# A change to a kernel

A Trainium2 kernel in raw Bass. Each change is traced through the code before it is run; then its result is given, and at the end why.

## The inputs

From the reference program:

~~~python
D_MODEL = 1024
BATCH = 1
SEQ = 1024
DEPTH = 1
CHUNK = 64
POOL_WIDTH = 1024
POOL_WINDOWS = (2, 4, 8, 16)
POOL_GROUPS = len(POOL_WINDOWS)
POOL_GROUP_WIDTH = POOL_WIDTH // POOL_GROUPS
HGRN_WIDTH = 1024
HGRN_EXPAND = 128
HGRN_HEADS = HGRN_WIDTH // HGRN_EXPAND
HGRN_HEAD_V = HGRN_WIDTH // HGRN_HEADS
MIX_WIDTH = POOL_WIDTH + HGRN_WIDTH
IN_WIDTH = 2 * POOL_WIDTH + 4 * HGRN_WIDTH
EPS = 1e-6
MIX_WIDTH_2 = D_MODEL
HEAD_DIM = 64
ATTN_WIDTH = MIX_WIDTH_2 // 2
ATTN_HEADS = ATTN_WIDTH // HEAD_DIM
SGU_WIDTH = MIX_WIDTH_2 - ATTN_WIDTH
SGU_GROUP_DIM = 64
SGU_GROUPS = SGU_WIDTH // SGU_GROUP_DIM
SGU_CHUNK = 128
DILATED_PATTERNS = ((128, 1), (512, 4), (2048, 16))
BLOCK_Q = 128
ROPE_THETA = 500000.0
ROT_DIM = HEAD_DIM // 4
ROT_HALF = ROT_DIM // 2
D_FF = ((8 * D_MODEL // 3 + 255) // 256) * 256
IN_PROJ_WIDTH = 3 * ATTN_WIDTH + 2 * SGU_WIDTH
RMS_EPS = 1e-6
LN_EPS = 1e-5
_drawn_inputs = setup_inputs
def setup_inputs(seed=0):
    out = dict(first_inputs(seed))
    for name, value in second_inputs(seed + 1).items():
        if name != "x":
            out[name + "_2"] = value
    return out
def setup_inputs(seed=0):
    import zlib
    import numpy as np
    out = dict(_drawn_inputs(seed))
    spreads = {}
    factors = {'ada_b': 3.178,
     'pool_scale': 12.975,
     'hgrn_norm_w': 10.055,
     'sgu_ln_gain_2': 6.401,
     'sgu_ln_bias_2': 35.819}
    for name, (base, spread) in spreads.items():
        noise = np.random.default_rng([zlib.crc32(name.encode()), seed]).standard_normal(out[name].shape)
        drawn = base * np.exp(spread * noise) if base else spread * noise
        out[name] = __import__('jax').numpy.asarray(drawn.astype(out[name].dtype))
    for name, factor in factors.items():
        out[name] = (out[name] * factor).astype(out[name].dtype)
    return out
~~~

## The kernel

This version passes the check below. Parts that the changes do not touch are left out, as marked.

~~~python
import math
from contextlib import ExitStack
import numpy as np
import concourse.bass as bass
import concourse.mybir as mybir
F32 = mybir.dt.float32
F32R = mybir.dt.float32r
I32 = mybir.dt.int32
ACT = mybir.ActivationFunctionType
ALU = mybir.AluOpType
AX = mybir.AxisListType
P = 128
D = 1024
S = 1024
KT = D // P
NT = S // P
HALF = 512
# ... lines 18 to 24 left out
DH = 64
AH = 8
ATT = 512
ROT = 8
SGU_G = 8
D_FF = 2816
FT = D_FF // P
EPS = 1e-6
# ... lines 33 to 38 left out
NEG = -1e30
VEC = [("c", 8), ("ada_b", 24), ("norm_pre_w", 8), ("pool_scale", 8), ("hgrn_lower_bounds", 8),
       ("hgrn_norm_w", 1), ("pre_mix_norm_2", 8), ("attn_out_norm_2", 4), ("sgu_out_norm_2", 4),
       ("pre_ffn_norm_2", 8), ("sgu_b_spatial_2", 8)]
VROW, VROWS = {}, 0
for _name, _n in VEC:
    VROW[_name] = VROWS
    VROWS += _n
U_HGRN = 0
U_POOL = U_HGRN + 4 * HEADS
U_OUT = U_POOL + 4 * GROUPS
U_IN2 = U_OUT + 16
U_OUT2 = U_IN2 + 20
U_GU = U_OUT2 + 8
U_DOWN = U_GU + 2 * FT
UNITS = U_DOWN + FT
RAW = 4
TASKS = 13
SPAN_TASK = [4, 5, 6, 8, 9, 10, 11]
# ... lines 58 to 64 stand in the diff
        def sb(name, shape, dt=F32):
            return ctx.enter_context(nc.sbuf_tensor(name, shape, dt))
        def sem(name):
            return ctx.enter_context(nc.semaphore(name))
        h_hi = sb("h_hi", [P, KT, S], F32R)
        h_lo = sb("h_lo", [P, KT, S], F32R)
        w_raw = sb("w_raw", [P, RAW, 1024])
        w_hi = sb("w_hi", [P, 2, 1024], F32R)
        w_lo = sb("w_lo", [P, 2, 1024], F32R)
        arena = sb("arena", [P, 27 * PAGE])
        ident = sb("ident", [P, P])
        ones = sb("ones", [P, P])
        cols = sb("cols", [P, VROWS])
        lvl_mask = sb("lvl_mask", [P, NL, 64], I32)
        st = sb("st", [P, 160])
        psum = ctx.enter_context(nc.psum_tensor("psum", [P, 8, HALF], F32))
        def page(i, n=1):
            return arena[:, i * PAGE:(i + n) * PAGE]
        def tiles(i, n=NT):
            return page(i, n).rearrange("p (t c) -> p t c", c=PAGE)
        def two_banks(slot):
            return psum[:, 2 * slot:2 * slot + 2, :].rearrange("p b n -> p (b n)")
        def col(name, i=0, n=1):
            return cols[:, VROW[name] + i:VROW[name] + i + n]
# ... lines 89 to 94 left out
        ss = st[:, 56:72]
        ms = st[:, 72:80]
        rstd = st[:, 80:88]
        end_decay = st[:, 88:96]
        mean = st[:, 96:104]
# ... lines 100 to 102 left out
        sums = st[:, 128:136]
# ... lines 104 to 116 left out
        S_A, S_B = 22, 24
# ... lines 118 to 124 left out
        vs_b, u_b, v_b, q_b, k_b = [page(4 * i, 4).rearrange("p (t c) -> p t c", c=ATT) for i in range(5)]
        SPAT, SPAT_T = 20, 21
        ROPE = page(22)
        ROPE_T = [page(23)[:, 0:512], page(23)[:, 512:1024], page(26)[:, 0:512]]
        JUNK3 = page(26)[:, 512:1024]
# ... lines 130 to 133 left out
        att_o = q_b
# ... lines 135 to 148 left out
        ss_done, ms_done, sqrt_done, rstd_done = sem("ss_done"), sem("ms_done"), sem("sqrt_done"), sem("rstd_done")
        xn_done, tr_full, hi_done, lo_tmp, lo_done = (sem("xn_done"), sem("tr_full"), sem("hi_done"),
                                                      sem("lo_tmp"), sem("lo_done"))
# ... lines 152 to 169 left out
        in2_free, in2_full, lnrow_in, spat_in, bias_in, freq_in = (
            sem("in2_free"), sem("in2_full"), sem("lnrow_in"), sem("spat_in"), sem("bias_in"), sem("freq_in"))
        gelu_done, mean_done, var_done, lnorm = sem("gelu_done"), sem("mean_done"), sem("var_done"), sem("lnorm")
        tril_done, spat_full, spat_tr, sgu_full, sgu_done = (sem("tril_done"), sem("spat_full"), sem("spat_tr"),
                                                             sem("sgu_full"), sem("sgu_done"))
        rope_step, trig_done, rope_done = sem("rope_step"), sem("trig_done"), sem("rope_done")
        s_full, s_moved, max_done, p_done, pt_full, pt_done, pv_full, den_done, ao_done = (
            sem("s_full"), sem("s_moved"), sem("max_done"), sem("p_done"), sem("pt_full"), sem("pt_done"),
            sem("pv_full"), sem("den_done"), sem("ao_done"))
        gate_silu, act_done, out_sent, mixn_done = sem("gate_silu"), sem("act_done"), sem("out_sent"), sem("mixn_done")
        ln2_done = sem("ln2_done")
# ... lines 181 to 186 left out
        def _(sp):
            for name, n in VEC:
                r = VROW[name]
                src = ap[name]
                src = src[0] if len(src.shape) > 2 else src
                if name == "sgu_b_spatial_2":
                    flat = src
                else:
                    flat = src.rearrange("a (r c) -> (a r) c", c=P)
# ... lines 196 to 200 left out
            for k in range(KT):
# ... lines 202 to 211 left out
            def load(s, dst, src):
                sp.dma_start(dst, src).then_inc(raw_in[s], 16)
            for s, c in enumerate((C_F, C_GH, C_V, C_Q)):
                load(s, slot_fm(s), w_in_fm[c])
            with sp.Fori(1, HEADS) as h:
                for s, c in enumerate((C_F, C_GH, C_V, C_Q)):
# ... lines 218 to 231 left out
            for b, blk in enumerate(IN2_BLOCKS):
# ... lines 233 to 239 left out
            for t in range(NT):
                sp.wait_ge(tr_full, 32)
# ... lines 242 to 260 left out
        def _(pool):
            unit_scale = ones[:].rearrange("p (a n) -> p a n", a=1).to_broadcast([P, KT, P])
# ... lines 263 to 281 left out
        def _(pe):
            def fm_half(c, out, half):
                o = out[:, half * HALF:(half + 1) * HALF]
                for k in range(KT):
                    wh = w_hi[:, c, k * P:(k + 1) * P]
                    wl = w_lo[:, c, k * P:(k + 1) * P]
                    xh = h_hi[:, k, half * HALF:(half + 1) * HALF]
                    xl = h_lo[:, k, half * HALF:(half + 1) * HALF]
                    pe.matmul(o, wh, xh, start=(k == 0), stop=False)
                    pe.matmul(o, wh, xl, start=False, stop=False)
                    mm = pe.matmul(o, wl, xh, start=False, stop=(k == KT - 1))
                return mm
            def fm_unit(c, out):
                fm_half(c, out, 0)
                return fm_half(c, out, 1)
            def tm_rows(c, kk, k, t, start, stop):
                xh = h_hi[:, k, t * P:(t + 1) * P]
                xl = h_lo[:, k, t * P:(t + 1) * P]
                wh = w_hi[:, c, kk * HALF:(kk + 1) * HALF]
                wl = w_lo[:, c, kk * HALF:(kk + 1) * HALF]
# ... lines 302 to 314 stand in the diff
            pe.wait_ge(const_in, 32)
            pe.transpose(psum[:, 4, 0:VROWS], arena[0:VROWS, JUNK0 * PAGE:JUNK0 * PAGE + P], ident[0:VROWS, 0:VROWS]).then_inc(vec_t, 1)
            pe.wait_ge(ada_acc, KT)
            pe.wait_ge(ones_set, 1)
            acc = page(ACC, 3)
            for f in range(16):
                mm = pe.matmul(psum[:, 5, f:f + 1], acc[:, f * P:(f + 1) * P], ones[:, 0:1], start=True, stop=True)
            mm.then_inc(mod_mm, 1)
            pe.wait_ge(row_in, 32)
            for n in range(2):
                pe.matmul(psum[:, n, :], ones[:], acc[:, 2 * D + n * HALF:2 * D + (n + 1) * HALF], start=True, stop=False)
                mm = pe.matmul(psum[:, n, :], ones[0:1, :], arena[0:1, ADAB * PAGE + n * HALF:ADAB * PAGE + (n + 1) * HALF],
                               start=False, stop=True)
            mm.then_inc(mod_mm, 1)
# ... lines 329 to 332 left out
            pe.wait_ge(hi_done, 8)
            pe.wait_ge(lo_done, 8)
# ... lines 335 to 338 left out
            def blocks128(x, i):
                return x[:, i * P:(i + 1) * P]
            def task_t0(h):
                pe.wait_ge(vt_done, h + 1)
                if not (type(h) is int and h == 0):
                    pe.wait_ge(ln_done, h)
                for i in range(NT):
                    mm = pe.transpose(blocks128(two_banks(2), i), blocks128(page(B_VT), i), ident[:])
                mm.then_inc(task_full, 1)
            def task_t1(h):
                pe.wait_ge(kdec_done, h + 1)
                if not (type(h) is int and h == 0):
                    pe.wait_ge(o1_done, h)
                for i in range(NT):
                    mm = pe.transpose(blocks128(two_banks(3), i), blocks128(page(B_KDT), i), ident[:])
                mm.then_inc(task_full, 1)
            def task_diag(h):
# ... lines 356 to 358 left out
                for i in range(NT):
                    mm = pe.matmul(blocks128(two_banks(2), i), blocks128(page(B_K), i), blocks128(page(B_Q), i), start=True, stop=True)
                mm.then_inc(task_full, 1)
            def task_span(h, j):
# ... lines 363 to 366 left out
                for i in range(NT):
                    mm = pe.matmul(blocks128(two_banks(SPAN_SLOT[j]), i), blocks128(page(B_KL + j % 2), i),
                                   blocks128(page(B_D[j % 3]), i), start=True, stop=True)
                mm.then_inc(task_full, 1)
            def task_u(h):
                pe.wait_ge(pick_done, NL * h + 2)
                pe.wait_ge(kd_done, h + 1)
                for i in range(NT - 1):
                    mm = pe.matmul(blocks128(two_banks(2), i), blocks128(KD, i), blocks128(V, i), start=True, stop=True)
                mm.then_inc(task_full, 1)
            def task_o(h):
# ... lines 378 to 380 left out
                for i in range(NT):
                    mm = pe.matmul(blocks128(two_banks(3), i), blocks128(V, i), blocks128(ATTN, i), start=True, stop=(i == 0))
                    if i:
                        mm = pe.matmul(blocks128(two_banks(3), i), blocks128(SST, i - 1), blocks128(page(B_QE), i), start=False, stop=True)
                mm.then_inc(task_full, 1)
            def task_ms(h):
                pe.wait_ge(sq_done, h + 1)
                for half in range(2):
                    mm = pe.matmul(psum[:, 4 + half, :], ones[:], page(B_SQ)[:, half * HALF:(half + 1) * HALF], start=True, stop=True)
                mm.then_inc(task_full, 1)
            def head(h, z):
                first = type(h) is int and h == 0
# ... lines 393 to 438 left out
            def pool_mix(g):
# ... lines 440 to 442 left out
                for dt in range(2):
# ... lines 444 to 447 left out
                    for half in range(2):
                        for c in range(2):
                            mm = pe.matmul(psum[:, 4 + 2 * dt + half, :], pw[:, c, dt * P:(dt + 1) * P],
# ... lines 451 to 504 left out
            pe.wait_ge(hi_done, 16)
            pe.wait_ge(lo_done, 16)
            def tm_block(u, first, on_last, free):
                for j in range(4):
                    pe.wait_ge(w_ready, u + (j + 1))
                    for kk in range(2):
                        k = 2 * j + kk
                        for t in range(NT):
                            if k == 0 and free is not None:
                                free(t)
                            mm = tm_rows(j % 2, kk, k, t, k == 0, k == KT - 1)
                            if k == KT - 1 and t < NT - 1:
# ... lines 517 to 519 left out
            with pe.Fori(1, 5) as b:
                tm_block(4 * b + U_IN2, False, in2_full, lambda t: pe.wait_ge(in2_free, 8 * b + (t - 7)))
            pe.wait_ge(in2_free, 40)
            pe.wait_ge(tril_done, 1)
            for g in range(SGU_G):
                mm = pe.transpose(blocks128(two_banks(0), g), blocks128(page(SPAT), g), ident[:])
            mm.then_inc(spat_full, 1)
            pe.wait_ge(rope_done, 2)
            transposes(2, lambda t, k: (q_b, k_b)[k // 4][:, t, (k % 4) * P:(k % 4 + 1) * P])
            pe.wait_ge(hi_done, 24)
            pe.wait_ge(lo_done, 24)
            pe.wait_ge(spat_tr, 1)
            def qk(n):
                i, h = n // AH, n % AH
                if n >= 2:
                    pe.wait_ge(s_moved, n - 1)
                po = DH * (h % 2)
                for c0 in range(0, (i + 1) * P, HALF):
                    c1 = min(c0 + HALF, (i + 1) * P)
                    o = two_banks(n % 2)[:, c0:c1]
                    qh, ql = [x[po:po + DH, h // 2, i * P:(i + 1) * P] for x in (h_hi, h_lo)]
                    kh, kl = [x[po:po + DH, 4 + h // 2, c0:c1] for x in (h_hi, h_lo)]
# ... lines 542 to 544 left out
                mm.then_inc(s_full, 1)
            def p_t(n):
                pe.wait_ge(p_done, n + 1)
                if n:
                    pe.wait_ge(pt_done, n)
                for j in range(n // AH + 1):
                    mm = pe.transpose(blocks128(two_banks(2), j), blocks128(probs[n % 4], j), ident[:])
                mm.then_inc(pt_full, 1)
            def pv(n):
                i, h = n // AH, n % AH
                pe.wait_ge(pt_done, n + 1)
                if n >= AH:
                    pe.wait_ge(ao_done, (n - AH) // 4 + 1)
                for j in range(i + 1):
# ... lines 559 to 581 stand in the diff
            def y_free(t):
                pe.wait_ge(ycp_done, 16 + t + 1)
            tm_block(U_OUT2 + 4, False, yb_full, y_free)
            pe.wait_ge(xn_done, 3 * NT)
            transposes(4, lambda t, k: Y[:, t, k * P:(k + 1) * P])
            pe.wait_ge(hi_done, 40)
            pe.wait_ge(lo_done, 40)
            def gu_unit(i, j, first):
                if not first:
                    pe.wait_ge(gate_silu if j % 2 == 0 else act_done, 2 * i + (j // 2 - 1))
                pe.wait_ge(w_ready, 4 * i + (U_GU + j + 1))
                fm_unit(j % 2, two_banks(j)).then_inc(w_used, 1)
            for j in range(4):
                gu_unit(0, j, True)
# ... lines 596 to 601 left out
        def _(act):
            A = act.activation
            def copy(out, in_):
                return A(out, in_, ACT.Copy)
            for t in range(NT):
                act.dma_start(tiles(X0)[:, t, :], ap["x"][0, t * P:(t + 1) * P, :]).then_inc(x_in[t], 16)
            act.wait_ge(cols_done, 1)
            A(silu_c, col("c", 0, 8), ACT.Silu).then_inc(silu_done, 1)
            act.wait_ge(lb_step, 1)
            A(lb_tmp, lb_tmp, ACT.Exp).then_inc(lb_exp, 1)
            def squares(n, src, junk, count):
                for t in range(NT):
                    if n + t:
                        act.wait_ge(ss_done, n + t)
                    A(junk, src(t), ACT.Square, accum_out=ss[:, t:t + 1]).then_inc(ss_done, 1)
# ... lines 617 to 626 stand in the diff
                        A(h_hi[:, k, :], src, ACT.Identity, scale=mul(k), bias=add(k) if add else 0.0).then_inc(hi_done, 1)
            act.wait_ge(vec_t, 1)
            for t in range(NT):
                act.wait_ge(x_in[t], 16)
                if t:
                    act.wait_ge(ss_done, t)
                A(page(JUNK0), tiles(X0)[:, t, :], ACT.Square, accum_out=ss[:, t:t + 1]).then_inc(ss_done, 1)
            root(0)
            act.wait_ge(mod_done, 2)
            take_hi(0, lambda k: mul_a[:, k:k + 1], lambda k: mod[:, k:k + 1])
            bB, qe, vt = page(B_B), page(B_QE), page(B_VT)
            def span_exp(h, j):
                act.wait_ge(d_done, NL * h + j + 1)
                A(page(B_D[j % 3]), page(B_D[j % 3]), ACT.Exp).then_inc(e_done, 1)
            def front(it, z0):
                act.wait_ge(w_used, z0 + 1)
                if not (type(it) is int and it == 0):
                    act.wait_ge(fc_done, it)
                A(page(B_SIG), two_banks(0), ACT.Sigmoid).then_inc(sig_done, 1)
            def gate_sig(it):
                act.wait_ge(w_used, 4 * it + 2)
                A(mix_slot(it), two_banks(1), ACT.Sigmoid).then_inc(gsig_done, 1)
            def log_f(it):
                act.wait_ge(fc_done, it + 1)
                A(bB, bB, ACT.Ln).then_inc(lf_done, 1)
            def decays(it):
                act.wait_ge(b_done, it + 1)
                A(end_decay, bB.rearrange("p (c t) -> p c t", t=P)[:, :, P - 1], ACT.Exp).then_inc(end_done, 1)
                act.wait_ge(dk_done, it + 1)
                A(page(B_KDT), page(B_KDT), ACT.Exp).then_inc(ek_done, 1)
            def take_q(it, z0):
                act.wait_ge(w_used, z0 + 4)
                if not (type(it) is int and it == 0):
# ... lines 660 to 664 left out
            def begin(h):
                span_exp(h, 0)
                span_exp(h, 1)
                if not (type(h) is int and h == 0):
                    o_squares(h - 1)
                act.wait_ge(b_done, h + 1)
                A(qe, bB, ACT.Exp).then_inc(eb_done, 1)
# ... lines 672 to 676 left out
            def o_squares(h):
                act.wait_ge(task_full, TASKS * h + TASK_O)
                A(page(B_SQ), two_banks(3), ACT.Square).then_inc(sq_done, 1)
            def o_norm(h):
                act.wait_ge(task_full, TASKS * h + TASK_MS)
                A(page(B_SQ), two_banks(2), ACT.Ln, scale=1.0 / P, bias=EPS).then_inc(ln_done, 1)
                act.wait_ge(ln_done, h + 1)
                A(page(B_SQ), page(B_SQ), ACT.Exp, scale=-0.5).then_inc(rs_done, 1)
# ... lines 685 to 692 left out
            def step(it):
# ... lines 694 to 696 left out
                if not (type(it) is int and it == 1):
# ... lines 698 to 711 left out
            def pool_in(g, j):
# ... lines 713 to 717 left out
                else:
                    A(mixp[2 * g + j // 2], two_banks(1), ACT.Sigmoid).then_inc(pgs_done, 1)
# ... lines 720 to 745 left out
            def ring_hi(s0, u0, srcs, j0=0):
                for a, src in enumerate(srcs):
# ... lines 748 to 750 left out
                    copy(h_hi[:, 2 * (j % 2) + a % 2, :], src).then_inc(sp_hi, 1)
            def y_squares(e, n, src):
                for t in range(NT):
# ... lines 754 to 756 left out
                    A(h_hi[:, 7, 0:HALF] if e == 2 else page(25)[:, 0:HALF], src(t), ACT.Square,
                      accum_out=ss[:, 8 * n + t:8 * n + t + 1]).then_inc(ysq_done, 1)
# ... lines 759 to 765 left out
            def residual_squares(n, done, spill, sem_out):
                for t in range(NT):
                    act.wait_ge(res_done, n + t + 1)
                    act.wait_ge(ss_done, done + t)
                    A(page(25), XR[:, t, :], ACT.Square, accum_out=ss[:, t:t + 1]).then_inc(ss_done, 1)
                    act.dma_start(spill[t], XR[:, t, :]).then_inc(sem_out, 16)
            root(1)
            act.wait_ge(rstd_done, 2)
            residual_squares(0, 8, x_mid[0], spilled[0])
            root(2)
            take_hi(1, lambda k: col("pre_mix_norm_2", k))
            act.wait_ge(tr_full, 16)
            act.wait_ge(ss_done, 16)
            act.dma_start(LN_ROWS[:, 0:512], ap["sgu_ln_gain_2"][0].partition_broadcast(P)).then_inc(lnrow_in, 16)
            act.dma_start(LN_ROWS[:, 512:1024], ap["sgu_ln_bias_2"][0].partition_broadcast(P)).then_inc(lnrow_in, 16)
            act.dma_start(page(SPAT).rearrange("p (g j) -> p g j", g=SGU_G), ap["sgu_w_spatial_2"][0].rearrange("g i j -> i g j")).then_inc(spat_in, 16)
            act.dma_start(page(25)[:, 0:P], ap["k_tril"]).then_inc(spat_in, 16)
            act.dma_start(ROPE[:, 320:328], ap["k_inv_freq"]).then_inc(freq_in, 16)
            act.wait_ge(rope_step, ROPE_STEPS)
            A(ROPE[:, 0:64], ROPE[:, 0:64], ACT.Sin).then_inc(trig_done, 1)
            A(ROPE[:, 64:128], ROPE[:, 64:128], ACT.Sin).then_inc(trig_done, 1)
# ... lines 787 to 809 stand in the diff
                act.wait_ge(pt_full, n + 1)
# ... lines 811 to 836 stand in the diff
            root(6)
            act.wait_ge(rstd_done, 7)
            residual_squares(NT, 32, x_mid[1], spilled[1])
            root(7)
            take_hi(4, lambda k: col("pre_ffn_norm_2", k))
            act.dma_start(ROW_F, ap["post_ffn_norm_2"][0].partition_broadcast(P)).then_inc(row_in, 16)
            act.wait_ge(spilled[1], 16 * NT)
            act.wait_ge(tr_full, 40)
            with act.Fori(0, FT // 2) as i:
                for j in range(2):
                    act.wait_ge(w_used, 4 * i + (U_GU + 2 * j + 1))
                    A(arena[:, bass.ds((2 * i + j) * PAGE, PAGE)], two_banks(2 * j), ACT.Silu).then_inc(gate_silu, 1)
            act.wait_ge(act_done, FT)
            act.wait_ge(w_used, U_DOWN)
            ring_hi(32, U_DOWN, actp)
            y_squares(2, 0, lambda t: y_half0[:, t, :])
            ring_hi(32 + FT, U_DOWN, actp, 11)
            y_squares(2, 1, lambda t: y_half1[:, t, :])
            root(8)
# ... lines 856 to 870 stand in the diff
                    elif add is None:
                        STT(h_lo[:, k, :], src, mul(k), hi, ALU.mult, ALU.subtract).then_inc(lo_done, 1)
                    else:
                        if k:
                            dve.wait_ge(lo_done, 8 * n + k)
                        TS(page(JUNK0), src, mul(k), add(k), ALU.mult, ALU.add).then_inc(lo_tmp, 1)
                        dve.wait_ge(lo_tmp, k + 1)
                        TT(h_lo[:, k, :], page(JUNK0), hi, ALU.subtract).then_inc(lo_done, 1)
            dve.memset(ones[:], 1.0).then_inc(ones_set, 1)
            dve.wait_ge(vec_t, 1)
            dve.tensor_copy(cols[:], psum[:, 4, 0:VROWS]).then_inc(cols_done, 1)
            dve.wait_ge(cols_done, 1)
            TT(lb_tmp, col("hgrn_lower_bounds", 0, 8), col("hgrn_lower_bounds", 0, 8), ALU.subtract).then_inc(lb_step, 1)
            dve.wait_ge(lb_exp, 1)
# ... lines 885 to 890 left out
            TS(one_lb, lb, -1.0, 1.0, ALU.mult, ALU.add).then_inc(lb_step, 1)
# ... lines 892 to 894 left out
            for k in range(KT):
                if k == 4:
                    dve.wait_ge(ss_done, NT)
                    stats(0, ss[:, 0:8], D, EPS)
                    for t in range(NT):
                        TS(x0[:, t, :], x0[:, t, :], rstd[:, t:t + 1], None, ALU.mult).then_inc(xn_done, 1)
                dve.wait_ge(ada_in[k % 3], 16 * (k // 3 + 1))
                w = page(ADA + 3 * (k % 3), 3)
                if k == 0:
                    TS(acc, w, silu_c[:, 0:1], None, ALU.mult).then_inc(ada_acc, 1)
                else:
                    dve.wait_ge(ada_acc, k)
                    STT(acc, w, silu_c[:, k:k + 1], acc, ALU.mult, ALU.add).then_inc(ada_acc, 1)
            dve.wait_ge(mod_mm, 1)
            TT(mod, psum[:, 5, 0:16], col("ada_b", 0, 16), ALU.add).then_inc(mod_done, 1)
            dve.wait_ge(mod_done, 1)
            STT(mul_a, mod[:, 8:16], 1.0, col("norm_pre_w", 0, 8), ALU.add, ALU.mult).then_inc(mod_done, 1)
# ... lines 912 to 915 left out
            take_lo(0, lambda k: mul_a[:, k:k + 1], lambda k: mod[:, k:k + 1])
# ... lines 917 to 922 left out
            def gate_f(it):
# ... lines 924 to 926 left out
                TS(sig, sig, one_lb[:, bass.ds(i, 1)], lb[:, bass.ds(i, 1)], ALU.mult, ALU.add).then_inc(f_done, 1)
                dve.wait_ge(f_done, it + 1)
                TS(kk_, sig, -1.0, 1.0, ALU.mult, ALU.add).then_inc(k_done, 1)
                TS(bb, sig, F_MIN, None, ALU.max).then_inc(fc_done, 1)
            def decay_sums(it, last=None):
                dve.wait_ge(lf_done, it + 1)
                if last is not None:
                    dve.wait_ge(task_full, last)
                for c in range(NT):
                    x = dve.tensor_tensor_scan(b_chunks[:, c, :], ones[:], b_chunks[:, c, :], 0.0, ALU.mult, ALU.add)
# ... lines 937 to 977 left out
            def states(h):
# ... lines 979 to 981 left out
                for c in range(NT - 1):
# ... lines 983 to 985 left out
                    else:
                        dve.wait_ge(s_done, (NT - 1) * h + c)
                        STT(sst[:, c * P:(c + 1) * P], sst[:, (c - 1) * P:c * P], end_decay[:, c:c + 1], u, ALU.mult, ALU.add).then_inc(s_done, 1)
            def spans(h, gate, f):
                at = [(TASKS * h + SPAN_TASK[min(j, 6) if j < 5 else 6], NL * h + j if j else h + 1) for j in range(NL)]
                if type(h) is not int:
# ... lines 992 to 999 left out
                if not (type(h) is int and h == 0):
                    back_3(h - 1)
                span_d(h, 2)
                if not (type(h) is int and h == 0):
# ... lines 1004 to 1025 left out
            def back_3(h):
                dve.wait_ge(rs_done, h + 1)
                t1 = page(B_ATT)
                STT(t1, two_banks(3), col("hgrn_norm_w"), page(B_SQ), ALU.mult, ALU.mult).then_inc(o1_done, 1)
# ... lines 1030 to 1055 left out
            def window(g):
                for c in range(2):
                    dve.wait_ge(pu_done, 2 * g + c + 1)
                    u = page(U_PAGES[g % 2][c])
                    src, w = u, 1
                    for a in range(g + 1):
                        dst = page((S_A, S_B)[a % 2])
                        dve.tensor_copy(dst[:, 0:w], src[:, 0:w]).then_inc(win_step, 1)
                        steps[0] += 1
                        wstep(TT(dst[:, w:S], src[:, w:S], src[:, 0:S - w], ALU.add))
                        src, w = dst, 2 * w
                    dve.wait_ge(rc_in, 16)
                    wstep(TT(src[:, 0:w], src[:, 0:w], page(RC)[:, 16 * g:16 * g + w], ALU.mult))
                    TT(u[:, 0:w], src[:, 0:w], u[:, 0:w], ALU.subtract).then_inc(win_step, 1)
                    steps[0] += 1
                    STT(u[:, w:S], src[:, w:S], 1.0 / w, u[:, w:S], ALU.mult, ALU.subtract).then_inc(pd_done, 1)
                    dve.wait_ge(pd_done, 2 * g + c + 1)
            def pool_out(g):
                for dt in range(2):
# ... lines 1075 to 1077 left out
                    STT(m, two_banks(2 + dt), col("pool_scale", 2 * g + dt), m, ALU.mult, ALU.mult).then_inc(pmix_done, 1)
# ... lines 1079 to 1088 left out
            def ring_lo(s0, u0, srcs, j0=0):
                for a, src in enumerate(srcs):
# ... lines 1091 to 1093 left out
                    TT(h_lo[:, k, :], src, h_hi[:, k, :].bitcast(F32), ALU.subtract).then_inc(sp_lo, 1)
            def y_copy(e, n, u_last, dst):
                for t in range(NT):
# ... lines 1097 to 1100 left out
                    dve.tensor_copy(dst(t), psum[:, t, :]).then_inc(ycp_done, 1)
            def post(e, m, y):
                dve.wait_ge(ysq_done, 16 * e + 16)
                dve.wait_ge(ycp_done, 16 * e + 16)
                TT(sums, ss[:, 0:8], ss[:, 8:16], ALU.add).then_inc(sum_done, 1)
                dve.wait_ge(sum_done, e + 1)
                stats(m, sums, D, EPS)
                for t in range(NT):
                    yy = y(t)
                    for i, (o, r) in enumerate(yy):
                        x = STT(o, o, rstd[:, t:t + 1], r, ALU.mult, ALU.mult)
# ... lines 1112 to 1115 left out
                    for i, (o, r) in enumerate(yy):
                        w = D // len(yy)
                        x = TT(XR[:, t, i * w:(i + 1) * w], XR[:, t, i * w:(i + 1) * w], o, ALU.add)
                    x.then_inc(res_done, 1)
            res_n = [0]
            def next_norm(m, done):
                dve.wait_ge(ss_done, done)
                stats(m, ss[:, 0:8], D, EPS)
                for t in range(NT):
                    TS(Y[:, t, :], XR[:, t, :], rstd[:, t:t + 1], None, ALU.mult).then_inc(xn_done, 1)
# ... lines 1126 to 1131 left out
            take_lo(1, lambda k: col("pre_mix_norm_2", k))
            dve.wait_ge(spat_in, 32)
            dve.wait_ge(tr_full, 16)
            sp3 = page(SPAT).rearrange("p (g j) -> p g j", g=SGU_G)
            tril = page(25)[:, 0:P].rearrange("p (a j) -> p a j", a=1).to_broadcast([P, SGU_G, P])
# ... lines 1137 to 1148 left out
            rstep(TT(ang.rearrange("p (t f) -> p t f", f=ROT),
                     posf.rearrange("p (t a) -> p t a", a=1).to_broadcast([P, NT, ROT]),
                     freq.rearrange("p (a f) -> p a f", a=1).to_broadcast([P, NT, ROT]), ALU.mult))
            rstep(TS(turns_i, ang, 1.0 / TWO_PI, None, ALU.mult))
            rstep(dve.tensor_copy(turns, turns_i))
            rstep(STT(ang, turns, -TWO_PI_HI, ang, ALU.mult, ALU.add))
            rstep(STT(ang, turns, -TWO_PI_LO, ang, ALU.mult, ALU.add))
            def wrapped(x):
                rstep(TS(wrap, x, math.pi, -TWO_PI, ALU.is_gt, ALU.mult))
                rstep(TT(x, x, wrap, ALU.add))
                rstep(TS(wrap, x, -math.pi, TWO_PI, ALU.is_lt, ALU.mult))
                rstep(TT(x, x, wrap, ALU.add))
                rstep(TS(x, x, PI_IN, -PI_IN, ALU.min, ALU.max))
            wrapped(ang)
# ... lines 1163 to 1172 stand in the diff
                for t in range(NT):
                    x = TS(vs_b[:, t, :], vs_b[:, t, :], mean[:, t:t + 1], rstd[:, t:t + 1], ALU.add, ALU.mult)
                x.then_inc(lnorm, 1)
                dve.wait_ge(lnorm, 1)
                row3 = [LN_ROWS[:, a * ATT:(a + 1) * ATT].rearrange("p (a c) -> p a c", a=1).to_broadcast([P, NT, ATT]) for a in range(2)]
                TT(vs_b, vs_b, row3[0], ALU.mult).then_inc(lnorm, 1)
                dve.wait_ge(lnorm, 2)
                TT(vs_b, vs_b, row3[1], ALU.add).then_inc(ln2_done, 1)
            def in2_copy(b, dst, scale):
                for t in range(NT):
                    if t < NT - 1:
                        dve.wait_ge(in2_full, 7 * b + t + 1)
                    else:
                        dve.wait_ge(w_used, U_IN2 + 4 * b + 4)
                    if scale is None:
                        dve.tensor_copy(dst[:, t, :], psum[:, t, :]).then_inc(in2_free, 1)
                    else:
                        TS(dst[:, t, :], psum[:, t, :], scale, None, ALU.mult).then_inc(in2_free, 1)
            sin4, cos4 = [x.rearrange("p (t a f) -> p t a f", t=NT, a=1).to_broadcast([P, NT, AH, ROT]) for x in (ang, ang2)]
# ... lines 1192 to 1198 stand in the diff
                rstep(TT(tmp[0], tmp[0], tmp[1], ALU.subtract))
                rstep(TT(tmp[1], x2, cos4, ALU.mult))
                rstep(TT(tmp[2], x1, sin4, ALU.mult))
# ... lines 1202 to 1218 stand in the diff
                i, hh = m // 2, m % 2
                dve.wait_ge(pv_full, 4 * m + 4)
                dve.reciprocal(r_den[:, 4 * hh:4 * hh + 4], den_[:, 4 * m:4 * m + 4]).then_inc(den_done, 1)
                dve.wait_ge(den_done, m + 1)
                for a in range(2):
                    o = att_o[:, i, hh * 256:(hh + 1) * 256].rearrange("p (e a d) -> p e a d", a=2, d=DH)[:, :, a, :]
                    src = psum[:, 6 + hh, :].rearrange("p (e a x d) -> p e a x d", a=2, x=2, d=DH)[:, :, a, a, :]
                    r = r_den[:, 4 * hh:4 * hh + 4].rearrange("p (e a x) -> p e a x", a=2, x=1)[:, :, a, :].to_broadcast([P, 2, DH])
                    x = TT(o, src, r, ALU.mult)
                x.then_inc(ao_done, 1)
            for n in range(AH * NT):
                i = n // AH
                w = (i + 1) * P
                dve.wait_ge(s_full, n + 1)
                if n >= 4:
                    dve.wait_ge(pt_full, n - 3)
                TT(probs[n % 4][:, 0:w], two_banks(n % 2)[:, 0:w], BIAS[:, PAGE - w:PAGE], ALU.add).then_inc(s_moved, 1)
                dve.wait_ge(s_moved, n + 1)
# ... lines 1237 to 1255 stand in the diff
            post(1, 6, lambda t: [(Y[:, t, :], POST_ROW)])
            next_norm(7, 40)
            take_lo(4, lambda k: col("pre_ffn_norm_2", k))
            with dve.Fori(0, FT // 2) as i:
                for j in range(2):
                    dve.wait_ge(gate_silu, 2 * i + (j + 1))
                    dve.wait_ge(w_used, 4 * i + (U_GU + 2 * j + 2))
                    a = arena[:, bass.ds((2 * i + j) * PAGE, PAGE)]
                    TT(a, a, two_banks(2 * j + 1), ALU.mult).then_inc(act_done, 1)
            ring_lo(32, U_DOWN, actp)
            y_copy(2, 0, U_DOWN + 11, lambda t: y_half0[:, t, :])
            ring_lo(32 + FT, U_DOWN, actp, 11)
            y_copy(2, 1, U_DOWN + 22, lambda t: y_half1[:, t, :])
            dve.wait_ge(row_in, 64)
            post(2, 8, lambda t: [(y_half0[:, t, :], ROW_F[:, 0:HALF]), (y_half1[:, t, :], ROW_F[:, HALF:D])])
def constants():
    i = np.arange(P)
    mask = np.zeros((P, NL, 64), np.int32)
    for j, w in enumerate(SPANS):
# ... lines 1275 to 1279 left out
    bias = np.where(n > 0, np.log(np.maximum(n, 1)), NEG).astype(np.float32)
    freq = np.float32(500000.0) ** (-np.arange(0, 2 * ROT, 2, dtype=np.float32) / np.float32(2 * ROT))
    count = np.array([[1.0 / min(t + 1, w) for t in range(16)] for w in POOL_WINDOWS], np.float32).reshape(1, 64)
    return {
# ... lines 1284 to 1286 left out
        "k_bias": bias,
# ... lines 1288 to 1290 left out
INPUTS = ["x", "c", "norm_pre_w", "ada_w", "ada_b", "w_in", "pool_w", "pool_scale", "hgrn_lower_bounds",
          "hgrn_norm_w", "w_out", "norm_post_w", "positions_2", "pre_mix_norm_2", "w_in_2", "sgu_ln_gain_2",
          "sgu_ln_bias_2", "sgu_w_spatial_2", "sgu_b_spatial_2", "attn_out_norm_2", "sgu_out_norm_2", "w_out_2",
# ... lines 1294 to 1308 left out
~~~

## The check

Each version is built for the chip and then run in the instruction-level simulator with its race detector on. The run must end, and the outputs must be finite and agree with the reference within bounds. A version can fail by a data race, a semaphore race, a deadlock, NaN or inf, wrong values, a read of memory that it has not written, or a refusal by the build. The simulator fills memory that was never written with NaN and refuses most reads of bytes that still belong to an earlier tile.

## Change 1, to the kernel above

~~~diff
--- before.py
+++ after.py
@@ -58,7 +58,10 @@
 SPAN_SLOT = [3, 2, 3, 3, 2, 3, 2]
 TASK_U, TASK_O, TASK_MS = 7, 12, 13
 C_U, C_G, C_Q, C_F, C_V, C_GH = 0, 8, 16, 24, 32, 40
-IN2_BLOCKS = [0, 1, 2, 3, 4]
+IN2_BLOCKS = [0, 4, 1, 2, 3]
+B_IQ, B_IK, B_IV, B_IU, B_IVS = [IN2_BLOCKS.index(_b) for _b in range(5)]
+N_SGU, N_SGU_SQ, N_SGU_NORM = 8, 17, 28
+MIX2_ORDER = [4, 5, 6, 7, 0, 1, 2, 3]
 def program(nc, ap):
     ctx = ExitStack()
     with ctx:
@@ -302,13 +305,15 @@
                 pe.matmul(psum[:, t, :], xh, wh, start=start, stop=False)
                 pe.matmul(psum[:, t, :], xh, wl, start=False, stop=False)
                 return pe.matmul(psum[:, t, :], xl, wh, start=False, stop=stop)
-            def transposes(n, src):
-                for k in range(KT):
-                    if k >= 2:
-                        pe.wait_ge(hi_done, 8 * n + k - 1)
-                        pe.wait_ge(lo_done, 8 * n + k - 1)
+            def transposes(n, src, order=range(KT), ready=None):
+                for a, k in enumerate(order):
+                    if ready is not None and ready[a]:
+                        pe.wait_ge(*ready[a])
+                    if a >= 2:
+                        pe.wait_ge(hi_done, 8 * n + a - 1)
+                        pe.wait_ge(lo_done, 8 * n + a - 1)
                     for t in range(NT):
-                        o = two_banks(2 + k % 2)[:, t * P:(t + 1) * P]
+                        o = two_banks(2 + a % 2)[:, t * P:(t + 1) * P]
                         mm = pe.transpose(o, src(t, k), ident[:])
                     mm.then_inc(tr_full, 1)
             pe.wait_ge(vec_in, 16 * len(VEC))
@@ -559,23 +564,26 @@
                     mm = pe.matmul(two_banks(3)[:, h * P:(h + 1) * P], blocks128(probs_t[n % 2], j),
                                    v_b[:, j, (h // 2) * P:(h // 2 + 1) * P], start=(j == 0), stop=(j == i))
                 mm.then_inc(pv_full, 1)
+            def sgu(g):
+                if g == 0:
+                    pe.wait_ge(ln2_done, 1)
+                if g >= 2:
+                    pe.wait_ge(sgu_done, g - 1)
+                pe.matmul(psum[:, 1 + 2 * (g % 2), :], blocks128(page(SPAT_T), g), vs_b[:, :, g * DH:(g + 1) * DH],
+                          start=True, stop=True).then_inc(sgu_full, 1)
             N = AH * NT
             for n in range(N + 3):
                 if n < N:
                     qk(n)
+                if 0 <= n - N_SGU < SGU_G:
+                    sgu(n - N_SGU)
                 if 0 <= n - 2 < N:
                     p_t(n - 2)
                 if 0 <= n - 3 < N:
                     pv(n - 3)
-            pe.wait_ge(ln2_done, 1)
-            pe.wait_ge(s_moved, N)
-            for g in range(SGU_G):
-                if g >= 2:
-                    pe.wait_ge(sgu_done, g - 1)
-                pe.matmul(psum[:, 2 + g % 2, :], blocks128(page(SPAT_T), g), vs_b[:, :, g * DH:(g + 1) * DH],
-                          start=True, stop=True).then_inc(sgu_full, 1)
-            pe.wait_ge(mixn_done, 2 * NT)
-            transposes(3, lambda t, k: (att_o, u_b)[k // 4][:, t, (k % 4) * P:(k % 4 + 1) * P])
+            pe.wait_ge(mixn_done, NT)
+            transposes(3, lambda t, k: (att_o, u_b)[k // 4][:, t, (k % 4) * P:(k % 4 + 1) * P], MIX2_ORDER,
+                       [None] * 4 + [(mixn_done, 2 * NT)] + [None] * 3)
             pe.wait_ge(hi_done, 32)
             pe.wait_ge(lo_done, 32)
             tm_block(U_OUT2, True, yb_full, None)
@@ -617,10 +625,10 @@
             def root(m):
                 act.wait_ge(ms_done, m + 1)
                 A(ms, ms, ACT.Sqrt).then_inc(sqrt_done, 1)
-            def take_hi(n, mul=None, add=None):
-                for k in range(KT):
-                    act.wait_ge(tr_full, 8 * n + k + 1)
-                    src = two_banks(2 + k % 2)
+            def take_hi(n, mul=None, add=None, order=range(KT)):
+                for a, k in enumerate(order):
+                    act.wait_ge(tr_full, 8 * n + a + 1)
+                    src = two_banks(2 + a % 2)
                     if mul is None:
                         copy(h_hi[:, k, :], src).then_inc(hi_done, 1)
                     else:
@@ -787,23 +795,24 @@
             act.wait_ge(tril_done, 1)
             act.dma_start(BIAS, ap["k_bias"]).then_inc(bias_in, 16)
             act.wait_ge(spilled[0], 16 * NT)
-            for b, dst in ((3, u_b), (4, vs_b)):
+            def gelu(b, dst, kw):
                 for t in range(NT):
                     if t < NT - 1:
                         act.wait_ge(in2_full, 7 * b + t + 1)
                     else:
                         act.wait_ge(w_used, U_IN2 + 4 * b + 4)
-                    kw = {"accum_out": sums[:, t:t + 1]} if b == 4 else {}
-                    A(dst[:, t, :], psum[:, t, :], ACT.Gelu, **kw).then_inc(in2_free, 1)
+                    A(dst[:, t, :], psum[:, t, :], ACT.Gelu, **kw(t)).then_inc(in2_free, 1)
+            gelu(B_IVS, vs_b, lambda t: {"accum_out": sums[:, t:t + 1]})
+            act.wait_ge(mean_done, 1)
+            for t in range(NT):
+                if t:
+                    act.wait_ge(var_done, t)
+                A(JUNK3, vs_b[:, t, :], ACT.Square, bias=mean[:, t:t + 1], accum_out=ss[:, t:t + 1]).then_inc(var_done, 1)
+            root(3)
+            gelu(B_IU, u_b, lambda t: {})
             act.wait_ge(spat_full, 1)
             copy(page(SPAT_T), two_banks(0)).then_inc(spat_tr, 1)
             take_hi(2)
-            def vs_variance():
-                act.wait_ge(mean_done, 1)
-                for t in range(NT):
-                    if t:
-                        act.wait_ge(var_done, t)
-                    A(JUNK3, vs_b[:, t, :], ACT.Square, bias=mean[:, t:t + 1], accum_out=ss[:, t:t + 1]).then_inc(var_done, 1)
             N = AH * NT
             def pt_copy(n):
                 w = (n // AH + 1) * P
@@ -811,26 +820,30 @@
                 if n >= 2:
                     act.wait_ge(pv_full, n - 1)
                 copy(probs_t[n % 2][:, 0:w], two_banks(2)[:, 0:w]).then_inc(pt_done, 1)
+            def mix_square(x, i, t, col_):
+                act.wait_ge(ss_done, 16 + i)
+                A(JUNK3, x[:, t, :], ACT.Square, accum_out=ss[:, col_:col_ + 1]).then_inc(ss_done, 1)
             for n in range(N + 2):
+                if n >= 2:
+                    pt_copy(n - 2)
                 if n < N:
                     w = (n // AH + 1) * P
                     act.wait_ge(max_done, n + 1)
                     A(probs[n % 4][:, 0:w], probs[n % 4][:, 0:w], ACT.Exp, bias=neg_max[:, n % 8:n % 8 + 1],
                       accum_out=den_[:, n:n + 1]).then_inc(p_done, 1)
-                if n >= 2:
-                    pt_copy(n - 2)
-                if n == 9:
-                    vs_variance()
-                if n == 12:
-                    root(3)
-            for a, (src, row, n) in enumerate(((att_o, ao_done, 2 * NT), (u_b, sgu_done, SGU_G))):
-                act.wait_ge(row, n)
-                for t in range(NT):
-                    act.wait_ge(ss_done, 16 + 8 * a + t)
-                    A(JUNK3, src[:, t, :], ACT.Square, accum_out=ss[:, t + 8 * a:t + 8 * a + 1]).then_inc(ss_done, 1)
-            root(4)
+                if 0 <= n - N_SGU_SQ < NT:
+                    act.wait_ge(sgu_done, SGU_G)
+                    mix_square(u_b, n - N_SGU_SQ, n - N_SGU_SQ, NT + n - N_SGU_SQ)
+                if n == N_SGU_NORM - 1:
+                    root(4)
+                if n >= N_SGU_NORM and n % 8 == 4 and (n - 12) // 8 < NT - 1:
+                    for t in range(0 if n == N_SGU_NORM else (n - 12) // 8, (n - 12) // 8 + 1):
+                        act.wait_ge(ao_done, 2 * t + 2)
+                        mix_square(att_o, NT + t, t, t)
+            act.wait_ge(ao_done, 2 * NT)
+            mix_square(att_o, 2 * NT - 1, NT - 1, NT - 1)
             root(5)
-            take_hi(3, lambda k: cols[:, VROW["attn_out_norm_2"] + k:VROW["attn_out_norm_2"] + k + 1])
+            take_hi(3, lambda k: cols[:, VROW["attn_out_norm_2"] + k:VROW["attn_out_norm_2"] + k + 1], order=MIX2_ORDER)
             act.dma_start(POST_ROW, ap["post_mix_norm_2"][0].partition_broadcast(P)).then_inc(row_in, 16)
             y_squares(1, 0, lambda t: Y[:, t, 0:HALF])
             y_squares(1, 1, lambda t: Y[:, t, HALF:D])
@@ -856,15 +869,19 @@
         @block.vector
         def _(dve):
             TT, TS, STT = dve.tensor_tensor, dve.tensor_scalar, dve.scalar_tensor_tensor
-            def stats(m, src, width, eps):
+            def mean_square(src, width, eps):
                 TS(ms, src, 1.0 / width, eps, ALU.mult, ALU.add).then_inc(ms_done, 1)
+            def invert(m):
                 dve.wait_ge(sqrt_done, m + 1)
                 dve.reciprocal(rstd, ms).then_inc(rstd_done, 1)
                 dve.wait_ge(rstd_done, m + 1)
-            def take_lo(n, mul=None, add=None):
-                for k in range(KT):
-                    dve.wait_ge(hi_done, 8 * n + k + 1)
-                    src = two_banks(2 + k % 2)
+            def stats(m, src, width, eps):
+                mean_square(src, width, eps)
+                invert(m)
+            def take_lo(n, mul=None, add=None, order=range(KT)):
+                for a, k in enumerate(order):
+                    dve.wait_ge(hi_done, 8 * n + a + 1)
+                    src = two_banks(2 + a % 2)
                     hi = h_hi[:, k, :].bitcast(F32)
                     if mul is None:
                         TT(h_lo[:, k, :], src, hi, ALU.subtract).then_inc(lo_done, 1)
@@ -1163,10 +1180,9 @@
             rstep(TS(ang2, ang, math.pi / 2, None, ALU.add))
             wrapped(ang2)
             assert steps_r[0] == ROPE_STEPS
-            def vs_mean():
-                dve.wait_ge(in2_free, 40)
+            def vs_norm():
+                dve.wait_ge(in2_free, NT * (B_IVS + 1))
                 TS(mean, sums, -1.0 / ATT, None, ALU.mult).then_inc(mean_done, 1)
-            def vs_norm():
                 dve.wait_ge(var_done, NT)
                 stats(3, ss[:, 0:8], ATT, LN_EPS)
                 dve.wait_ge(lnrow_in, 32)
@@ -1192,7 +1208,7 @@
             tmp = [x.rearrange("p (t h f) -> p t h f", t=NT, h=AH) for x in ROPE_T]
             def rotate(i, x):
                 dve.wait_ge(trig_done, 2)
-                dve.wait_ge(in2_free, NT * (i + 1))
+                dve.wait_ge(in2_free, NT * ((B_IQ, B_IK)[i] + 1))
                 x1, x2 = [x.rearrange("p t (h d) -> p t h d", d=DH)[:, :, :, a * ROT:(a + 1) * ROT] for a in range(2)]
                 rstep(TT(tmp[0], x1, cos4, ALU.mult))
                 rstep(TT(tmp[1], x2, sin4, ALU.mult))
@@ -1202,17 +1218,17 @@
                 rstep(dve.tensor_copy(x1, tmp[0]))
                 TT(x2, tmp[1], tmp[2], ALU.add).then_inc(rope_done, 1)
                 dve.wait_ge(rope_done, i + 1)
-            in2_copy(0, q_b, DH ** -0.5)
+            in2_copy(B_IQ, q_b, DH ** -0.5)
             rotate(0, q_b)
-            in2_copy(1, k_b, None)
+            vs_norm()
+            in2_copy(B_IK, k_b, None)
             rotate(1, k_b)
-            in2_copy(2, v_b, None)
-            def spatial():
-                for g in range(SGU_G):
-                    dve.wait_ge(sgu_full, g + 1)
-                    ug = u_b[:, :, g * DH:(g + 1) * DH]
-                    STT(ug, psum[:, 2 + g % 2, :].rearrange("p (t c) -> p t c", c=DH), col("sgu_b_spatial_2", g), ug,
-                        ALU.add, ALU.mult).then_inc(sgu_done, 1)
+            in2_copy(B_IV, v_b, None)
+            def spatial(g):
+                dve.wait_ge(sgu_full, g + 1)
+                ug = u_b[:, :, g * DH:(g + 1) * DH]
+                STT(ug, psum[:, 1 + 2 * (g % 2), :].rearrange("p (t c) -> p t c", c=DH), col("sgu_b_spatial_2", g), ug,
+                    ALU.add, ALU.mult).then_inc(sgu_done, 1)
             take_lo(2)
             dve.wait_ge(bias_in, 16)
             def attended(m):
@@ -1237,19 +1253,22 @@
                 dve.reduce_max(neg_max[:, n % 8:n % 8 + 1], probs[n % 4][:, 0:w], AX.X, negate=True).then_inc(max_done, 1)
                 if n >= 6 and n % 4 == 2:
                     attended((n - 6) // 4)
-                if n == 8:
-                    vs_mean()
-                if n == 12:
-                    vs_norm()
+                if 0 <= n - N_SGU < SGU_G:
+                    spatial(n - N_SGU)
+                if n == N_SGU_NORM - 2:
+                    dve.wait_ge(ss_done, 16 + NT)
+                    mean_square(ss[:, NT:2 * NT], ATT, EPS)
+                if n == N_SGU_NORM:
+                    invert(4)
+                if 0 <= n - N_SGU_NORM < NT:
+                    t = n - N_SGU_NORM
+                    TS(u_b[:, t, :], u_b[:, t, :], rstd[:, t:t + 1], None, ALU.mult).then_inc(mixn_done, 1)
             attended(2 * NT - 1)
-            spatial()
-            for a, x in enumerate((att_o, u_b)):
-                dve.wait_ge(ss_done, 24 + 8 * a)
-                stats(4 + a, ss[:, 8 * a:8 * a + 8], ATT, EPS)
-                for t in range(NT):
-                    TS(x[:, t, :], x[:, t, :], rstd[:, t:t + 1], None, ALU.mult).then_inc(mixn_done, 1)
-                dve.wait_ge(mixn_done, NT * (a + 1))
-            take_lo(3, lambda k: cols[:, VROW["attn_out_norm_2"] + k:VROW["attn_out_norm_2"] + k + 1])
+            dve.wait_ge(ss_done, 16 + 2 * NT)
+            stats(5, ss[:, 0:NT], ATT, EPS)
+            for t in range(NT):
+                TS(att_o[:, t, :], att_o[:, t, :], rstd[:, t:t + 1], None, ALU.mult).then_inc(mixn_done, 1)
+            take_lo(3, lambda k: cols[:, VROW["attn_out_norm_2"] + k:VROW["attn_out_norm_2"] + k + 1], order=MIX2_ORDER)
             y_copy(1, 0, U_OUT2 + 4, lambda t: Y[:, t, 0:HALF])
             y_copy(1, 1, U_OUT2 + 8, lambda t: Y[:, t, HALF:D])
             dve.wait_ge(row_in, 48)
~~~

### Trace

1. The hunks, in order.
   - Constants: `IN2_BLOCKS = [0, 4, 1, 2, 3]`; positions q 0, vs 1, k 2, v 3, u 4; `MIX2_ORDER`; loop offsets 8, 17, 28.
   - PE `transposes`: order and `ready` arguments, slot `2 + a % 2`.
   - PE attention loop: `sgu(g)` moved inside at n = 8..15, banks 1 and 3. The waits `s_moved, N` and `mixn_done, 2 * NT` are removed, and `mixn_done, NT` precedes `transposes(3)`.
   - ACT: `take_hi` order; Gelu blocks reordered; variance and `root(3)` moved earlier; `pt_copy` before Exp; squares inside the loop.
   - DVE: `stats` split in two; `take_lo` order; `vs_norm` moved; `spatial(g)` in the loop; u_b normalised at n = 28..35; att_o normalised at the end.

2. Block order. PE waits `in2_free` at 8b + t - 7. Block 0 gets 8 increments from DVE, block 1 gets 8 from ACT (Gelu of vs), blocks 2 and 3 get theirs from DVE, and block 4 from ACT. Could increments of two engines mix? ACT's first in block 1 needs `in2_full` 8. That comes from PE's k = 7 pass of block 1, after its k = 0 pass has waited `in2_free` up to 8. The same holds at 16, 24 and 32, so each value has one meaning. `rotate` waits 8 and 24, and `vs_norm` waits 16: right for positions 0, 2 and 1. The SP body that uses `blk` is left out.

3. The early vs statistics. DVE order is copy q, rotate q, `vs_norm`. It waits `in2_free` 16 and sets `mean_done` 1. ACT then does 8 squares (`var_done` 8), DVE sets `ms_done` 4, ACT's `root(3)` gives `sqrt_done` 4, and `invert(3)` follows. ACT goes to the u block only afterwards, while PE needs only DVE copies for blocks 2 and 3. No cycle appears. `JUNK3` is the second half of page 26 and `ROPE_T[2]` is the first half, so they are disjoint.

4. `sgu` banks. For n = 8..15, i = 1 and qk is 256 columns wide: bank 0 for even n, bank 2 for odd n. sgu(0) uses bank 1, sgu(1) bank 3, sgu(7) bank 3. Does something else still hold bank 1? The SPAT transposes did; `pe.wait_ge(spat_tr, 1)` covers their ACT reader. In2 data in bank 3 is released by `in2_free` 40. Reuse by g = 2 waits `sgu_done` 1, which is spatial(0). Bank 1 next serves qk(32), 640 columns wide, which waits `s_moved` 31. DVE issues that after spatial(7) in its strict FIFO. Each output is 8 x 64 = 512 fp32, one bank, as the Trainium skill's PSUM page demands. u_b was written by ACT; `in2_free` 40 on PE, then `sgu_full`, orders it before `spatial`.

5. Loop liveness. Take n = 10. PE does qk(10) (`s_moved` 9), sgu(2) (`sgu_done` 1, from DVE trip 8), p_t(8) (`p_done` 9), pv(7) (`pt_done` 8). ACT trip 10 does pt_copy(8), which needs `pt_full` 9 from PE trip 10, and then Exp(10). DVE trip 10 runs attended(1), which waits `pv_full` 8, set by pv(7) in PE trip 10; that needs pt_copy(7) in ACT trip 9. All producers sit at an earlier or equal trip ahead of their consumers. pv(12) waits `ao_done` 2, from DVE trip 10. The loop moves.

6. Squares. ACT n = 17..24 waits `ss_done` 16..23 and brings it to 24, columns 8..15. DVE n = 26 waits 24 and sets `ms_done` 5; ACT n = 27 does `root(4)`; DVE n = 28 inverts. At ACT n = 28, t = 0, 1, 2 wait `ao_done` 2, 4, 6; the sixth is attended(5) at DVE n = 26. n = 36, 44, 52, 60 give t = 3..6, and t = 7 follows the loop. The total is 32, which matches `residual_squares(NT, 32, ...)`. DVE overwrites u_b only after `ss_done` 24, and att_o only after 32. `rstd` is rewritten by `invert(5)` long after the n = 35 use.

7. The removed waits before `transposes(3)`. Formerly `mixn_done` 16 implied that DVE had finished every attended call. Now PE needs `mixn_done` 8, reached at DVE n = 35, far before the end. What protects banks 4 to 7?
   - a = 0 (k = 4, source u_b) writes `two_banks(2)`, banks 4 and 5. The last reader is pt_copy(63). pv(63) began with `pe.wait_ge(pt_done, n + 1)` = 64, so this is ordered.
   - a = 1 (k = 5) writes `two_banks(3)`, banks 6 and 7. `ready[1]` is None, and `if a >= 2` skips the hi/lo waits.
   - Bank 6 was last read by attended(14) in DVE n = 62. p_t(63) waited `p_done` 64, which follows `max_done` 64 from DVE trip 63, after attended(14). Ordered.
   - Bank 7 holds heads 4..7, the results of pv(60)..pv(63). Its reader is attended(15), with hh = 1: `src = psum[:, 6 + hh, :]`. It starts after `pv_full` 64, does a reciprocal, waits `den_done` 16, then does two `TT` reads and increments `ao_done` to 16.

8. Does any PE wait imply `ao_done` 16 before a = 1? PE's last `ao_done` wait is in pv(60)..pv(63): (60 - 8) // 4 + 1 = 14, also 14 for n = 63. After pv(63) comes only `pe.wait_ge(mixn_done, NT)`, already met. Trip a = 2 waits `hi_done` 25, and a = 4 waits `mixn_done` 16; both would imply attended(15) but come too late. So the transposes of a = 1 with t = 4..7 write bank 7 while nothing orders them after attended(15)'s reads. The left-out lines inside qk precede the last `pv_full` increment and cannot supply this edge, because attended(15) itself waits for that increment. The Trainium skill's PSUM page has TensorE writes meeting VectorE reads in one bank and quadrant as a collision, so bank 7 has to be guarded by a semaphore.

9. Remaining places. `MIX2_ORDER` is the same on PE, ACT and DVE: trip a uses slot 2 + a % 2, and ACT and DVE count 8n + a + 1. Row k of `cols` and plane k of h_hi stay matched. u_b for the first four is complete at `mixn_done` 8; att_o is read from a = 4 behind `mixn_done` 16. h_hi plane 4 is rewritten after `tr_full` 25, which PE sets after its qk reads.

10. Weighing. Counts, block order and early SGU hold up. The one fault is structural: the removed `mixn_done` 16 was also the guard of PSUM bank 7, and the second transpose trip overwrites it with no edge from attended(15). The missing order is there on every schedule, even where timing leaves the values right. The race detector is expected to report PE writing `two_banks(3)` against DVE's last attention read.

Verdict before the run: it fails with a data race (chance of passing: 5 in 100).

### Result

The version failed with a data race.

~~~text
PsumBankConflict: PSUM bank conflict (core 0): DVE READ(psum) and the earlier PE WRITE(psum) both use PSUM bank 7, partitions 0-31, and nothing orders them: the earlier instruction is PE instruction #6005 and engine DVE is only synchronized with PE instructions through #5989.
Prior Instruction I-4833 :  PE Matmult out=[dt.float32@psum_set+3968:[[4096, 128], [1, 128]]] in=[dt.float32@ident_set:[[128, 128], [1, 128]], dt.float32@arena_set+7808:[[27648, 128], [1, 128]]] start_tensor_calc=True stop_tensor_calc=True is_transpose=True tile_size=(128, 128) tile_position=(0, 0)  update:S[tr_full]++1
Current Instruction I-8961 : DVE TensorTensor wait:S[den_done]>=16 out=[dt.float32@arena_set+16128:[[27648, 128], [128, 2], [1, 64]]] in=[dt.float32@psum_set+3584:[[4096, 128], [256, 2], [1, 64]], dt.float32@st_set+116:[[160, 128], [2, 2], [0, 64]]] op=AluOpType.mult 
~~~

## Trying a fix

Step 8 found this: PE instruction #6005, transpose output `psum_set+3968`, writes in bank 7, and nothing orders it against DVE's `TensorTensor` behind `den_done` 16, which reads that bank. PE lacks an `ao_done` 16 edge before trip a = 1; `ready[1]` supplies it, leaving trip 0 early.

~~~diff
--- before.py
+++ after.py
@@ -584,5 +584,5 @@
             pe.wait_ge(mixn_done, NT)
             transposes(3, lambda t, k: (att_o, u_b)[k // 4][:, t, (k % 4) * P:(k % 4 + 1) * P], MIX2_ORDER,
-                       [None] * 4 + [(mixn_done, 2 * NT)] + [None] * 3)
+                       [None, (ao_done, 2 * NT)] + [None] * 2 + [(mixn_done, 2 * NT)] + [None] * 3)
             pe.wait_ge(hi_done, 32)
             pe.wait_ge(lo_done, 32)
~~~

`ao_done` reaches 16 only with the last read of attended(15), so every write of trip 1 to banks 6 and 7 now follows it. The new wait cannot deadlock: attended(15) needs `pv_full` 64, which PE gives earlier. No count changes, and 16 is the final value of the semaphore. The remaining risk is a second fault that this stop hid, in the reordered `take_hi` and `take_lo` or in the left-out lines; the printed counts hold. Chance of passing: 90 in 100.

The patched version passed the check.

The pass confirms that the wait on `ao_done` cures the bank 7 race, and the simulator found no second fault behind it; the patched version was not run on a chip. The reported transpose is t = 7 of trip a = 1 and writes only the last 128 columns of bank 7; t = 4..7 together fill the bank. The wait stands before all eight transposes of the trip, so t = 0..3 wait too, although their writes to bank 6 were already ordered by step 7. It gives up the overlap of trip a = 1 with that call, and PE's queue holds trips 2 and 3 behind it. The printed code shows no other place to mend.

## Why change 1 failed

The deciding rule, from the Trainium skill's PSUM page, is that two engines must not touch one PSUM bank in the same 32 partitions unless something orders them.

Before the change `pe.wait_ge(mixn_done, 2 * NT)` protected the bank, because DVE issues those increments after `attended(2 * NT - 1)`.

A chip would be at risk too (not run): by the same page overlap raises `PSUM_COLLISION` and the reader mostly gets wrong data. A read that comes wholly after the transposes takes transposed u_b values instead of attention results.

The trace in hindsight. The verdict before the run was right, by the right cause. Steps 7 and 8 decided it: the first found no wait at a = 1, and the second showed that the last wait on `ao_done` in PE asks for only 14.

The patched version's pass settles for the simulator the doubts about early `sgu` in banks 1 and 3, the `in2_free` counts and the loop's liveness. Step 2 noted that the SP body using `blk` is left out; the pass covers that body as well. Step 8 set aside the left-out lines inside qk by an argument from `pv_full`, and the report that nothing orders the two accesses bears that out.

To carry over. When a change weakens or moves a semaphore wait so that work can start early, list every PSUM bank that work touches and every SBUF range it reads or writes, and find, for each earlier conflicting access by another engine, the wait that still covers it, especially in trips that a loop's own guard (here `if a >= 2`) skips.
